# Two-layer conditioned transformer trunk with sparse attention for 256 tokens

A Trainium2 kernel in Tile, and a series of changes to it. Each change is traced through the code, then its result is given.

The kernel runs six phases (feed-forward, mixing, feed-forward, for each of two layers) on two blocks of 128 tokens, with block 0 kept up to `LAG` + 1 items ahead of block 1 by `both`. Weights arrive by DMA into `rawp`, and `pump` splits each one queued in `seq` with `k="w"` into a `whi` and a `wlo` tile; `ring` records which uses of the `NB` slots are finished, by block 1 or by `ada_finish`. Each product with a split weight is three float32r matmuls, in `mm3` or in `joint_gen`, accumulated in one of eight PSUM banks that `take` and `give` pass around. The vector and scalar engines evacuate the banks, update `x`, compute the norms (with GpSimd taking the power in `finish_stats`) and write the next operand into `hThi` and `hTlo`. The code is scheduled by hand: `defer`, `hook` and the generators fix the order of the instructions, and semaphores generated from the tile accesses order the engines.

## The inputs

The reference program's inputs, by name, type and shape:

~~~text
x: float32 [1, 256, 1024]
c: float32 [1, 1024]
positions: int32 [1, 256]
ada_w: float32 [2, 1024, 9216]
ada_b: float32 [2, 9216]
norm_ffn1: float32 [2, 1024]
ffn1_w_in: float32 [2, 1024, 5632]
ffn1_w_out: float32 [2, 2816, 1024]
norm_mix: float32 [2, 1024]
mix_w_in: float32 [2, 1024, 2884]
sgu_w: float32 [2, 4, 128, 128]
sgu_b: float32 [2, 4, 128]
mix_w_out: float32 [2, 1024, 1024]
norm_ffn2: float32 [2, 1024]
ffn2_w_in: float32 [2, 1024, 5632]
ffn2_w_out: float32 [2, 2816, 1024]
final_norm: float32 [1024]
~~~

## The kernel

This version passes the check below. Parts that the changes do not touch are left out, as marked.

~~~python
import math
from contextlib import ExitStack
import concourse.bass as bass
import concourse.tile as tile
from concourse import mybir
from concourse.masks import make_identity
from concourse._compat import with_exitstack
F32 = mybir.dt.float32
F32R = mybir.dt.float32r
I32 = mybir.dt.int32
AF = mybir.ActivationFunctionType
ALU = mybir.AluOpType
AX = mybir.AxisListType
P = 128
D = 1024
KD = D // P
DFF = 2816
KF = DFF // P
DEPTH = 2
EPS = 1e-6
NB = 11
LEADJ = 8
LAG = {"f": 7, "m": 6}
NRAW = 8
HOLD = 3
TAIL = 2
VX = 188
ADA_D = 8
D_EVP = 0
D_V = 0
D_V2 = 0
D_K = 0
D_Q = 0
D_SC = 12
EV_D = 1
TR_D = 3
MA0 = 12
MA1 = 30
NG = 4
GW = D // NG
SJ = D // (2 * GW)
AMIX = 0
PEJ = 4
RED_ACT = 1
SCOL = 3
SPUMP = 0
FA0 = 20
FA1 = 66
NSRAW = 8
NV = 2
GAP = 0
VA1 = 5
VA2 = 1
VA3 = 4
VB1 = 4
VB2 = 1
F0 = 22
F1 = 64
ADA0_ACT = 1
COL_D = 2
YH = 1
TRL = 5
XPOS = 0
WLEAD = 0
U_IT = 7
U_KT = 10
U_QT = 14
U_S = 16
U_PT = 21
U_PV = 25
U_SG = 18
U_SO = 22
U_TA = 23
U_EA = 23
U_V = 23
U_SC = 20
U_PE = 23
U_VA = 16
TKS = 2
U_KE = 9
U_QE = 12
PQ = 1
SQ_D = 1
NEG = -3.0e38
TAKEN = -3.2e38
BIG = 1.0e30
INV_FREQ = [1.0, 0.1939227432012558, 0.03760603070259094, 0.007292664609849453,
# ... lines 88 to 90 left out
PI_IN = 3.1415925
@with_exitstack
def trunk(ctx, tc, x_in, c_in, pos_in, ada_w, ada_b, norm_ffn1, ffn1_w_in, ffn1_w_out,
# ... lines 94 to 96 left out
    V, S, G, T = nc.vector, nc.scalar, nc.gpsimd, nc.tensor
    ctx.enter_context(tc.manual_schedule())
    const = ctx.enter_context(tc.tile_pool(name="const", bufs=1))
    small = ctx.enter_context(tc.tile_pool(name="small", bufs=2))
    rawp = ctx.enter_context(tc.tile_pool(name="rawp", bufs=NRAW))
    hlp = ctx.enter_context(tc.tile_pool(name="hlp", bufs=NB))
    aap = ctx.enter_context(tc.tile_pool(name="aap", bufs=2))
    vecp = ctx.enter_context(tc.tile_pool(name="vecp", bufs=NV))
    bankp = ctx.enter_context(tc.tile_pool(name="bankp", bufs=1, space=bass.MemoryType.PSUM))
    banks = [bankp.tile([P, 512], F32, name=f"bank{i}") for i in range(8)]
    def take():
        return banks.pop(0)
    def give(*ts):
        banks.extend(ts)
    def bcast_row(ap_row, n):
        return bass.AP(tensor=ap_row.tensor, offset=ap_row.offset, ap=[[0, P], [1, n]])
    ident = const.tile([P, P], F32, name="ident")
    make_identity(nc, ident)
    c_raw = const.tile([P, KD], F32, name="c_raw")
    nc.sync.dma_start(c_raw, c_in.rearrange("o (p j) -> (o p) j", p=P))
    ccol = const.tile([P, KD], F32, name="ccol")
    S.activation(ccol, c_raw, AF.Silu)
    negm = const.tile([P, 2 * P], F32, name="negm")
    V.memset(negm, 1.0)
    ones = const.tile([P, P], F32R, name="ones")
    V.tensor_copy(ones, negm[:, :P])
    mhalf = const.tile([P, 16], F32, name="mhalf")[:, :1]
    G.memset(mhalf, -0.5)
    def causal_mask():
        G.memset(negm, 0.0)
        G.affine_select(out=negm, in_=negm, pattern=[[-1, 2 * P]], compare_op=ALU.is_ge, fill=NEG,
                        base=P, channel_multiplier=1)
    posi = const.tile([P, 2], I32, name="posi")
    sbT = const.tile([P, DEPTH, 4], F32, name="sbT")
    cosT = const.tile([P, 2, 16], F32, name="cosT")
    sinT = const.tile([P, 2, 16], F32, name="sinT")
    def load_small():
        for b in range(2):
            G.dma_start(posi[:, b:b + 1], pos_in[:, b * P:(b + 1) * P].rearrange("o p -> p o"))
        for l in range(DEPTH):
            G.dma_start(sbT[:, l, :], sgu_b[l].rearrange("g t -> t g"))
    def rope_tables():
        posf = small.tile([P, 2], F32, name="posf", tag="posf")
        V.tensor_copy(posf, posi)
        yield
        invt = small.tile([P, 8], F32, name="invt", tag="invt")
        for i, f in enumerate(INV_FREQ):
            V.memset(invt[:, i:i + 1], f)
            yield
        for b in range(2):
            V.tensor_scalar(ang[:, b, :], invt, posf[:, b:b + 1], None, op0=ALU.mult)
            yield
        nf = const.tile([P, 2, 8], F32, name="nf")
        ni = const.tile([P, 2, 8], I32, name="ni")
        t2 = const.tile([P, 2, 8], F32, name="t2")
        for m in (2048.0, 1.0):
            V.tensor_scalar(nf, ang, 1.0 / (2 * math.pi * m), None, op0=ALU.mult)
            yield
            V.tensor_copy(ni, nf)
            yield
            V.tensor_copy(nf, ni)
            yield
            for cc in (C1, C2, C3):
                V.scalar_tensor_tensor(ang, nf, -cc * m, ang, op0=ALU.mult, op1=ALU.add)
                yield
        V.tensor_scalar(nf, ang, math.pi, None, op0=ALU.is_gt)
        yield
        V.tensor_scalar(t2, ang, -math.pi, None, op0=ALU.is_lt)
        yield
        V.tensor_tensor(nf, nf, t2, op=ALU.subtract)
        yield
        for cc in (C1, C2, C3):
            V.scalar_tensor_tensor(ang, nf, -cc, ang, op0=ALU.mult, op1=ALU.add)
            yield
        V.tensor_scalar(ang, ang, PI_IN, -PI_IN, op0=ALU.min, op1=ALU.max)
        yield
        S.activation(sinT[:, :, 8:16], ang, AF.Sin)
        yield
        S.activation(sinT[:, :, 0:8], ang, AF.Sin, scale=-1.0)
        yield
        V.scalar_tensor_tensor(t2, ang, -1.0, ang, op0=ALU.mult, op1=ALU.max)
        yield
        V.tensor_scalar(t2, t2, -1.0, math.pi / 2, op0=ALU.mult, op1=ALU.add)
        yield
        S.activation(cosT[:, :, 0:8], t2, AF.Sin)
        yield
        S.activation(cosT[:, :, 8:16], t2, AF.Sin)
        yield
    x = [const.tile([P, D], F32, name=f"x{b}") for b in range(2)]
    xm = [const.tile([P, D], F32, name=f"xm{b}") for b in range(2)]
    cols = const.tile([P, DEPTH, 96], F32, name="cols")
    ab = const.tile([P, DEPTH, 3, 2, KD], F32, name="ab")
    accs = [None]
    hThi = const.tile([P, 2, KD, P], F32R, name="hThi")
    hTlo = const.tile([P, 2, KD, P], F32R, name="hTlo")
    ang = const.tile([P, 2, 8], F32, name="ang")
# ... lines 193 to 195 left out
    def add_w(src, kt, cols):
        seq.append(dict(k="w", src=src, kt=kt, cols=cols))
        n_w[0] += 1
    def add_ada(l, v, kind, scale, gn):
        return [dict(k="a", l=l, v=v, j=j, kind=kind, scale=scale, gn=gn) for j in range(KD)]
    def ffn_units(w_in, w_out):
        u = []
        chunks = [(c, 512) for c in range(0, DFF - 511, 512)]
        chunks.append((len(chunks) * 512, DFF - len(chunks) * 512))
        for c0, w in chunks:
            kt = 1024 // w
# ... lines 207 to 215 left out
    MIX_CHUNKS = [("idx", 2560 - VX, 324 + VX), ("k", 1536, 512), ("q", 1024, 512), ("va", 512, 512),
# ... lines 217 to 240 left out
    def vecs(l, names):
        r = []
        for nm in names:
            kind, i = nm[0], int(nm[1])
            gn = (norm_ffn1, norm_mix, norm_ffn2)[i - 1]
            v = (i - 1) * 3 + {"B": 0, "A": 1, "G": 2}[kind]
            r += add_ada(l, v, kind, 1.0 if i == 2 else 0.5, gn[l])
        return r
# ... lines 249 to 276 left out
    W = []
# ... lines 278 to 283 left out
    def defer(n, fn):
        pend.append([n, fn])
    def item_done():
        run = []
        for p_ in pend:
            p_[0] -= 1
        run = [p_ for p_ in pend if p_[0] <= 0]
        for p_ in run:
            pend.remove(p_)
        for p_ in run:
            p_[1]()
    def flush():
        while pend:
            pend.pop(0)[1]()
    def dma_fill():
        while dp[0] < len(seq):
            e = seq[dp[0]]
            if e["k"] == "s":
                if n_s[0] - n_sd[0] >= NSRAW:
                    break
                n_s[0] += 1
            else:
                if n_r[0] - n_rd[0] >= NRAW:
                    break
                n_r[0] += 1
            if e["k"] == "s":
                t = startp[0].tile([P, D], F32, name="sraw", tag="sraw")
            else:
                t = rawp.tile([P, D], F32, name="raw", tag="raw")
            e["raw"] = t
            if n_x[0] < 2 and n_s[0] == (3, 5)[n_x[0]] or e["k"] == "w" and n_x[0] < 2:
                b = n_x[0]
                nc.sync.dma_start(x[b], x_in[0, b * P:(b + 1) * P, :])
# ... lines 317 to 327 left out
            else:
                l, v, j = e["l"], e["v"], e["j"]
                if j == KD - 1 and e["kind"] == "G":
                    e["vec"] = vecp.tile([P, D], F32, name="vec", tag="vec")
# ... lines 332 to 335 left out
    def ada_finish(e, hi, lo, slot):
        def run():
            t = e["vec"]
            for h in range(2):
                sl = slice(h * 512, h * 512 + 512)
                ps = tp_tile()
                T.matmul(ps, ones, hi[:, sl], start=True, stop=False)
                T.matmul(ps, ones, lo[:, sl], start=False, stop=True)
                V.tensor_tensor(t[:, sl], ps, t[:, sl], op=ALU.add)
                give(ps)
            vec[(e["l"], e["kind"], e["v"] // 3 + 1)] = t
            ring[slot] = True
        return run
    have = set()
    def col_bias(l, i, kind, cs, k0):
        n = cs.shape[-1]
        v = (i - 1) * 3 + (kind == "A")
        bias = cols[:, l, v * KD + k0:v * KD + k0 + n]
        have.add((l, i, kind))
        if kind == "A":
            gn = cols[:, l, 72 + (i - 1) * KD + k0:72 + (i - 1) * KD + k0 + n]
            dst = ab[:, l, i - 1, 0, k0:k0 + n]
            V.scalar_tensor_tensor(dst, cs, 1.0, bias, op0=ALU.add, op1=ALU.add)
            V.tensor_tensor(dst, dst, gn, op=ALU.mult)
        else:
            V.tensor_tensor(ab[:, l, i - 1, 1, k0:k0 + n], cs, bias, op=ALU.add)
    def col_finish(e, acc):
        def run():
            cs = small.tile([P, KD], F32, name="cs", tag="cs")
            def half(h):
                ps = transposes(lambda i: acc[:, (h * 4 + i) * P:(h * 4 + i + 1) * P], 4)
                def red():
                    V.tensor_reduce(cs[:, h * 4:h * 4 + 4], ps.rearrange("p (k t) -> p k t", k=4),
                                    axis=AX.X, op=ALU.add)
                    if h == 1:
                        col_bias(e["l"], e["v"] // 3 + 1, e["kind"], cs, 0)
                evac_later(EV_D, red)
            half(0)
            defer(COL_D, lambda: half(1))
        return run
    def pump(quota=2, force=False):
        dma_fill()
        if hold[0] > 0 and not force:
            return
        while sp[0] < len(seq) and quota > 0:
            e = seq[sp[0]]
            if e["k"] == "s":
# ... lines 383 to 385 left out
                continue
            need = e["k"] == "w" or (e["kind"] == "G" and e["j"] == KD - 1)
            r = len(ring)
            if e["k"] == "w" and not force and len(W) - wcur[0] >= lead[0]:
                break
            if need and r >= NB and not ring[r - NB]:
                assert not force, (r, ring[r - NB:], wcur, [q[0] for q in pend])
                break
            if e["k"] == "a":
                j = e["j"]
                if j == 0:
                    aacc = accs[0] = aap.tile([P, D], F32, name="aacc", tag="aacc")
                    if ADA0_ACT:
                        S.activation(aacc, e["raw"], AF.Copy, scale=ccol[:, 0:1])
                    else:
                        V.tensor_scalar(aacc, e["raw"], ccol[:, 0:1], None, op0=ALU.mult)
                else:
                    aacc = accs[0]
                    V.scalar_tensor_tensor(aacc, e["raw"], ccol[:, j:j + 1], aacc,
                                           op0=ALU.mult, op1=ALU.add)
                if j == KD - 1 and e["kind"] != "G":
                    defer(ADA_D, col_finish(e, aacc))
            if need:
                ring.append(False)
                hi = hlp.tile([P, D], F32R, name="whi", tag="whi")
                lo = hlp.tile([P, D], F32R, name="wlo", tag="wlo")
                if e["k"] == "w":
                    n = e["kt"] * e["cols"]
                    src = e["raw"][:, :n]
                    quota -= 1
                else:
                    n = D
                    src = aacc
                S.activation(hi[:, :n], src, AF.Copy)
                V.tensor_tensor(lo[:, :n], src, hi[:, :n].bitcast(F32), op=ALU.subtract)
                if e["k"] == "w":
                    e["hi"], e["lo"], e["slot"] = hi, lo, r
                    W.append(e)
                else:
                    defer(ADA_D, ada_finish(e, hi, lo, r))
            sp[0] += 1
            n_rd[0] += 1
            dma_fill()
    wcur = [0, 0]
    lead = [NB]
    def next_w(b):
        while wcur[b] >= len(W):
            pump(1, force=True)
        e = W[wcur[b]]
        wcur[b] += 1
        kt, cols = e["kt"], e["cols"]
        n = kt * cols
        return (e["hi"][:, :n].rearrange("p (k c) -> p k c", k=kt),
                e["lo"][:, :n].rearrange("p (k c) -> p k c", k=kt), e["slot"])
    def release(b, w):
        if b == 1:
            ring[w[2]] = True
    def split_T(ps, hi, lo):
        S.activation(hi, ps, AF.Copy)
        V.tensor_tensor(lo, ps, hi.bitcast(F32), op=ALU.subtract)
    def mm3(ps, ahi, alo, whi, wlo, first, last):
        T.matmul(ps, ahi, whi, start=first, stop=False)
        T.matmul(ps, ahi, wlo, start=False, stop=False)
        T.matmul(ps, alo, whi, start=False, stop=last)
    rstd = {}
    HALF = [slice(0, 512), slice(512, 1024)]
    PARTS = [slice(0, 512), slice(512, 768), slice(768, 1024)]
    ssq = {}
    def square(b, sl, first):
        if first:
            ssq[b] = [small.tile([P, 4], F32, name="ss", tag="ss"), 0]
        ss, c = ssq[b]
        S.activation(xm[b][:, sl], x[b][:, sl], AF.Square, accum_out=ss[:, c:c + 1])
        ssq[b][1] += 1
        if ssq[b][1] == 3:
            V.tensor_tensor(ss[:, 0:1], ss[:, 0:1], ss[:, 1:2], op=ALU.add)
    def finish_stats(b):
        ss, n = ssq[b]
        ms = small.tile([P, 1], F32, name="ms", tag="ms")
        V.tensor_scalar(ms, ss[:, 0:1], ss[:, n - 1:n], D * EPS, op0=ALU.add, op1=ALU.add)
        r = small.tile([P, 1], F32, name="rstd", tag="rstd")
        G.tensor_tensor(r, ms, mhalf, op=ALU.pow)
        rstd[b] = r
    def norm_scale(b, h):
        V.tensor_scalar(xm[b][:, HALF[h]], x[b][:, HALF[h]], rstd[b], D ** 0.5, op0=ALU.mult, op1=ALU.mult)
    def norm_T(b, l, i, h):
        assert (l, i, "A") in have and (l, i, "B") in have
        hi, lo = hT[b]
        ps = transposes(lambda q: xm[b][:, (h * 4 + q) * P:(h * 4 + q + 1) * P], 4)
        y = xm[b].rearrange("p (k t) -> p k t", k=KD)
        for q in range(4):
            k = h * 4 + q
            A, B = ab[:, l, i - 1, 0, k:k + 1], ab[:, l, i - 1, 1, k:k + 1]
            if h < YH:
                S.activation(y[:, k, :], ps[:, q * P:(q + 1) * P], AF.Identity, bias=B, scale=A)
            else:
                V.tensor_scalar(y[:, k, :], ps[:, q * P:(q + 1) * P], A, B, op0=ALU.mult, op1=ALU.add)
        give(ps)
        def split():
            sl = slice(h * 4, h * 4 + 4)
            S.activation(hi[:, sl, :], y[:, sl, :], AF.Copy)
            V.tensor_tensor(lo[:, sl, :], y[:, sl, :], hi[:, sl, :].bitcast(F32), op=ALU.subtract)
        return split
    def update(b, l, i, acc, sl):
        V.scalar_tensor_tensor(xm[b][:, sl], acc, 1.0 if i == 2 else 0.5, vec[(l, "G", i)][:, sl],
                               op0=ALU.mult, op1=ALU.mult)
        V.tensor_tensor(x[b][:, sl], x[b][:, sl], xm[b][:, sl], op=ALU.add)
    def final_scale(b, sl):
        V.scalar_tensor_tensor(x[b][:, sl], x[b][:, sl], D ** 0.5, fin_g[0][:, sl], op0=ALU.mult, op1=ALU.mult)
    def after_sub(b, pi):
        if pi + 1 < len(phases):
            _, l2, i2, _ = phases[pi + 1]
            finish_stats(b)
            hold[0] = HOLD
            def fin():
                for h in range(2):
                    norm_scale(b, h)
            def tr():
                for fn in [norm_T(b, l2, i2, h) for h in range(2)]:
                    fn()
            defer(1, fin)
            defer(TRL, tr)
        else:
            finish_stats(b)
            for sl in (HALF if b == 0 else PARTS)[1:]:
                final_scale(b, sl)
            V.tensor_scalar(x[b][:, HALF[0]], x[b][:, HALF[0]], rstd[b], None, op0=ALU.mult)
            nc.sync.dma_start(out[0, b * P:(b + 1) * P, HALF[0]], x[b][:, HALF[0]])
            S.activation(x[b][:, HALF[1]], x[b][:, HALF[1]], AF.Copy, scale=rstd[b])
            S.dma_start(out[0, b * P:(b + 1) * P, HALF[1]], x[b][:, HALF[1]])
    def project(b, pi, n, operand, hook):
        _, l, i, _ = phases[pi]
        final = pi + 1 == len(phases)
        parts = PARTS if final and b == 1 else HALF
        bk = [take() for _ in parts]
        acc = [t[:, :sl.stop - sl.start] for t, sl in zip(bk, parts)]
        def part(k, w, h):
            ahi, alo = operand(k)
            mm3(acc[h], ahi, alo, w[0][:, 0, parts[h]], w[1][:, 0, parts[h]], k == 0, k == n - 1)
        for k in range(n - TAIL):
            w = next_w(b)
            release(b, w)
            for h in range(len(parts)):
                part(k, w, h)
            hook(k)
            yield
        ws = [next_w(b) for _ in range(TAIL)]
        for h, sl in enumerate(parts):
            for i_ in range(TAIL):
                part(n - TAIL + i_, ws[i_], h)
                if h + 1 == len(parts):
                    release(b, ws[i_])
            if h < 2:
                hook(n - TAIL + h)
            update(b, l, i, acc[h], sl)
            give(bk[h])
            if h == 0 and SQ_D and not final:
                defer(SQ_D, lambda b=b, sl=sl: square(b, sl, True))
            else:
                square(b, sl, h == 0)
            if final and h + 1 == len(parts):
                final_scale(b, parts[0])
            if h + 1 == len(parts):
                after_sub(b, pi)
            elif b == 1:
                hold[0] = 1 << 20
            if h != 1 or len(parts) == 2:
                yield
    def ffn_gen(b, pi, env):
        hi, lo = hT[b]
        f = 0
        for c0, w in chunks[:1]:
            kt = 1024 // w
            acc = [take() for _ in range(2)]
            for k0 in range(0, KD, kt):
                for s in range(2):
                    w_ = next_w(b)
                    wh, wl = w_[:2]
                    release(b, w_)
                    for kk in range(kt):
                        k = k0 + kk
                        mm3(acc[s][:, :w], hi[:, k, :], lo[:, k, :], wh[:, kk, :], wl[:, kk, :],
                            k == 0, k == KD - 1)
                    last = k0 + kt == KD and s == 1
                    if last:
                        def ev(acc=acc, f=f, w=w):
                            a = xm[b][:, 512:1024]
                            S.activation(a[:, :w], acc[0][:, :w], AF.Silu)
                            V.tensor_tensor(a[:, :w], a[:, :w], acc[1][:, :w], op=ALU.mult)
                            give(*acc)
                            def tr(n=w // P):
                                aThi, aTlo = env["aThi"], env["aTlo"]
                                ps = transposes(lambda i: a[:, i * P:(i + 1) * P], n)
                                def ev2():
                                    split_T(ps[:, :n * P].rearrange("p (k t) -> p k t", k=n),
                                            aThi[:, f:f + n, b, :], aTlo[:, f:f + n, b, :])
                                evac_later(EV_D, ev2)
                            defer(TR_D, tr)
                        defer(EV_D, ev)
                    yield
            f += w // P
        aThi, aTlo = env["aThi"], env["aTlo"]
        yield from project(b, pi, KF, lambda k: (aThi[:, k, b, :], aTlo[:, k, b, :]), lambda k: None)
    def joint_gen(env):
        aThi, aTlo = env["aThi"], env["aTlo"]
        f = chunks[0][1] // P
        for c0, w in chunks[1:]:
            kt, nj = 1024 // w, w // P
            acc = [take() for _ in range(nj)]
            for k0 in range(0, KD, kt):
                for s in range(2):
# ... lines 597 to 599 left out
                    release(1, w_)
                    last = k0 + kt == KD and s == 1
                    for j in range(nj):
                        o = acc[j][:, s * 256:(s + 1) * 256]
                        sl = slice(j * P, (j + 1) * P)
                        for kk in range(kt):
                            k = k0 + kk
                            ahi, alo = hThi[:, :, k, :], hTlo[:, :, k, :]
                            first = k == 0 and s == 0
                            T.matmul(o, wh[:, kk, sl], ahi, start=first, stop=False,
                                     skip_group_check=True)
                            T.matmul(o, wh[:, kk, sl], alo, start=False, stop=False,
                                     skip_group_check=True)
                            T.matmul(o, wl[:, kk, sl], ahi, start=False, stop=k == KD - 1,
                                     skip_group_check=True)
                    if last:
                        for j in range(nj):
                            a = xm[0][:, j * 256:(j + 1) * 256]
                            S.activation(a, acc[j][:, :256], AF.Silu)
                            V.tensor_tensor(a, a, acc[j][:, 256:], op=ALU.mult)
                            give(acc[j])
                            if j % 2:
                                a2 = xm[0][:, (j - 1) * 256:(j + 1) * 256].rearrange(
                                    "p (f b t) -> p f b t", f=2, b=2)
                                split_T(a2, aThi[:, f + j - 1:f + j + 1], aTlo[:, f + j - 1:f + j + 1])
                    yield
            f += nj
    def rope(t, nh, b, pool):
        v = t.rearrange("p (h d) -> p h d", d=64)
        xr = v[:, :, 0:16]
        t1 = pool.tile([P, 8, 16], F32, name="rt", tag="rt", bufs=1)
        V.tensor_tensor(t1[:, :nh, 0:8], v[:, :, 8:16],
                        sinT[:, b:b + 1, 0:8].to_broadcast([P, nh, 8]), op=ALU.mult)
        V.tensor_tensor(t1[:, :nh, 8:16], v[:, :, 0:8],
                        sinT[:, b:b + 1, 8:16].to_broadcast([P, nh, 8]), op=ALU.mult)
        V.tensor_tensor(xr, xr, cosT[:, b:b + 1, :].to_broadcast([P, nh, 16]), op=ALU.mult)
        V.tensor_tensor(xr, xr, t1[:, :nh], op=ALU.add)
# ... lines 637 to 639 left out
    def tp_tile():
        m = tp_n[0]
        tp_n[0] += 1
        if m - 2 in tp_ev:
            tp_ev.pop(m - 2)()
        t = tp_bank[m] = take()
        return t
    def evac_later(n, fn, tiles=1):
        done = []
        mine = range(tp_n[0] - tiles, tp_n[0])
        def run():
            if not done:
                done.append(1)
                fn()
                give(*[tp_bank.pop(m) for m in mine])
        for m in mine:
            tp_ev[m] = run
# ... lines 657 to 659 left out
    def transposes(src, n):
        ps = tp_tile()
        for i in range(n):
            T.transpose(ps[:, i * P:(i + 1) * P], src(i), ident)
        return ps
    def sgu_prep(l, env):
# ... lines 666 to 669 left out
        wT = const.tile([P, 4, P], F32, name="sguT", tag="sguT")
        def fin():
            ps = transposes(lambda i: wr[:, i, :], 4)
            S.activation(wT.rearrange("p g t -> p (g t)"), ps, AF.Copy)
            give(ps)
        env["sgu_fin"] = fin
        env["sgu_T"] = wT
    def copy(dve, out, src):
        if dve:
            V.tensor_copy(out, src)
        else:
            S.activation(out, src, AF.Copy)
    def mix_gen(b, pi, env):
# ... lines 683 to 690 left out
        def at(u, fn):
            hooks.setdefault(u, []).append(fn)
        st = {}
        def evac_idx():
            acc = st["acc_idx"]
            t = pool.tile([P, 512], F32, name="idx", tag="row", bufs=4)
            S.activation(t[:, 0:320], acc[:, VX:VX + 320], AF.Copy)
            S.activation(t[:, 384:388], acc[:, VX + 320:VX + 324], AF.Copy)
            copy(D_V2, vS[:, b, 512 - VX:512], acc[:, 0:VX])
            give(acc)
            rope(t[:, 0:320], 5, b, pool)
            S.activation(t[:, 320:384], t[:, 256:320], AF.Copy)
            st["idx"] = t
        def tr_idx():
            t = st["idx"]
            st["tp_idx"] = transposes(lambda i: t[:, i * P:(i + 1) * P], 3)
        def ev_idx():
            ps = st["tp_idx"]
            qiT = pool.tile([P, 2, P], F32, name="qiT", tag="qiT", bufs=1)
            S.activation(qiT.rearrange("p a t -> p (a t)"), ps[:, 0:2 * P], AF.Copy)
            S.activation(kiT[:, b * P:(b + 1) * P], ps[:, 2 * P:3 * P], AF.Copy)
            st["qiT"] = qiT
# ... lines 713 to 724 left out
        def relu():
            rl = pool.tile([P, 4, 2 * P], F32, name="rl", tag="big")
            for e in range(2):
                S.activation(rl[:, e::2, :nk], st["lg"][e][:, :, :nk], AF.Relu)
                give(st["lgb"][e])
            st["rl"] = rl
        def score():
            rl, t = st["rl"], st["idx"]
            sc = pool.tile([P, 2 * P], F32, name="score", tag="score")
            st["sc"] = sc[:, :nk]
            prev = negm[:, 2 * P - nk:]
            for h in range(4):
                V.scalar_tensor_tensor(sc[:, :nk], rl[:, h, :nk], t[:, 384 + h:385 + h], prev,
                                       op0=ALU.mult, op1=ALU.add)
                prev = sc[:, :nk]
        def topk(r0, r1):
            sc = st["sc"]
            for r in range(r0, r1):
                m8 = small.tile([P, 8], F32, name="m8", tag="m8")
                V.max(out=m8, in_=sc)
                V.match_replace(out=sc, in_to_replace=m8, in_values=sc, imm_value=TAKEN)
        def mask():
            sc = st["sc"]
            V.scalar_tensor_tensor(sc, sc, TAKEN, negm[:, 2 * P - nk:], op0=ALU.not_equal,
                                   op1=ALU.is_gt)
        def evac_qk(nm):
            t = pool.tile([P, 512], F32, name="row", tag="row", bufs=4)
            if nm == "q":
                S.activation(t, st["acc_q"], AF.Copy, scale=0.125)
            else:
                S.activation(t, st["acc_k"], AF.Copy)
            give(st["acc_" + nm])
            rope(t, 8, b, pool)
            st[nm] = t
        def tr_qk(nm):
            t = st[nm]
            st["tp_" + nm] = transposes(lambda i: t[:, i * P:(i + 1) * P], 4)
        def ev_k():
            copy(D_K, kT[:, :, b * P:(b + 1) * P], st["tp_k"].rearrange("p (a t) -> p a t", a=4))
        def ev_q():
            qT = pool.tile([P, 4, P], F32, name="qT", tag="qT", bufs=1)
            copy(D_Q, qT.rearrange("p a t -> p (a t)"), st["tp_q"])
            st["qT"] = qT
            st["nmx"] = small.tile([P, 8], F32, name="nmx", tag="nmx")
            st["sum"] = small.tile([P, 8], F32, name="sum", tag="sum")
# ... lines 770 to 781 left out
        def s_ev(g):
            sS = pool.tile([P, 4, 2 * P], F32, name="sS", tag="big")
# ... lines 784 to 791 left out
        def soft(g):
            sS, nmx, sm = st["S", g], st["nmx"], st["sum"]
            for hh in range(4):
                h = g * 4 + hh
                S.activation(sS[:, hh, :nk], sS[:, hh, :nk], AF.Exp, bias=nmx[:, h:h + 1],
                             accum_out=sm[:, h:h + 1])
        def recip(g):
            sm = st["sum"]
            V.reciprocal(sm[:, g * 4:g * 4 + 4], sm[:, g * 4:g * 4 + 4])
        def scale_p(g):
            sS, sm = st["S", g], st["sum"]
            for hh in range(4):
                h = g * 4 + hh
                if not D_SC >> (2 * b + g) & 1:
                    S.activation(sS[:, hh, :nk], sS[:, hh, :nk], AF.Copy, scale=sm[:, h:h + 1])
                else:
                    V.tensor_scalar(sS[:, hh, :nk], sS[:, hh, :nk], sm[:, h:h + 1], None, op0=ALU.mult)
        def tr_p(g):
            sS = st["S", g]
            st["tp_P", g] = [transposes(lambda i: sS[:, i, s * P:(s + 1) * P], 4) for s in range(ns)]
        def ev_p(g):
            pt = pool.tile([P, 4, 2, P], F32, name="PT", tag="PT")
            st["PT", g] = pt
            for s in range(ns):
                copy(D_EVP >> (2 * b + g) & 1, pt[:, :, s, :],
                     st["tp_P", g][s].rearrange("p (a t) -> p a t", a=4))
        def evac_v():
            copy(D_V, vS[:, b, :512 - VX], st["acc_v"][:, :512 - VX])
            give(st["acc_v"])
# ... lines 821 to 832 left out
        def evac_att():
            nhi, nlo = st["aout"]
            split_T(st["pv"].rearrange("p (k t) -> p k t", k=4), nhi[:, 4:8, :], nlo[:, 4:8, :])
            give(st["pv"])
        def evac_gelu(nm):
            t = pool.tile([P, 512], F32, name=nm, tag="row", bufs=4)
            S.activation(t, st["acc_" + nm], AF.Gelu)
            give(st["acc_" + nm])
            st[nm] = t
        def sgu_mm():
            va = st["va"]
            ps = take()
            for g in range(4):
                T.matmul(ps[:, g * P:(g + 1) * P], wT[:, g, :], va[:, g * P:(g + 1) * P],
                         start=True, stop=True)
            st["mixed"] = ps
        def sgu_out():
            ps, u = st["mixed"], st["u"]
            for g in range(4):
                sl = slice(g * P, (g + 1) * P)
                V.scalar_tensor_tensor(u[:, sl], ps[:, sl], sbT[:, l, g:g + 1], u[:, sl],
                                       op0=ALU.add, op1=ALU.mult)
            give(ps)
        def tr_a():
            u = st["u"]
            st["tp_a"] = transposes(lambda i: u[:, i * P:(i + 1) * P], 4)
        def ev_a():
            nhi, nlo = hT[b]
            split_T(st["tp_a"].rearrange("p (k t) -> p k t", k=4), nhi[:, 0:4, :], nlo[:, 0:4, :])
            st["aout"] = (nhi, nlo)
        def at_tr(u, tr, ue, ev, tiles=1):
            run = []
            def tr_():
                tr()
                run.append(evac_later(None, ev, tiles))
            at(u, tr_)
            at(ue, lambda: run[0]())
# ... lines 870 to 912 left out
        def operand(j):
            ahi, alo = st["aout"]
            return ahi[:, j, :], alo[:, j, :]
        def hook(j):
            for fn in hooks.get(u_i + j, ()):
                fn()
        yield from project(b, pi, KD, operand, hook)
    sguT = {}
    cbc = {}
    su = {}
    def start_views(g):
        su[g] = []
        for _ in range(KD // SJ):
            while seq[spos[0]]["k"] != "s":
                spos[0] += 1
            e = seq[spos[0]]
            spos[0] += 1
            e["done"] = True
            su[g] += [e["raw"][:, q * 2 * GW:(q + 1) * 2 * GW] for q in range(SJ)]
    def start_pe(g):
        for j in range(PEJ):
            T.matmul(su["dps"][g % 2], su["diag"][:, j, :], su[g][j], start=j == 0, stop=j == PEJ - 1)
    def start_acc(g, n=0):
        acc = su["acc"][:, g % 2 * 512:g % 2 * 512 + 512]
        prev = su["dps"][g % 2]
        for j in range(PEJ, KD):
            V.scalar_tensor_tensor(acc, su[g][j], ccol[:, j:j + 1], prev, op0=ALU.mult, op1=ALU.add)
            prev = acc
            if KD - 1 - j < n:
                pump(1, force=True)
        n_sd[0] += KD // SJ
        if g + 2 >= NG:
            give(su["dps"][g % 2])
    def start_col(g):
        ps = su["cps"] = tp_tile()
        for c in range(4):
            o = g % 2 * 512 + (c + 2) % 4 * P
            T.transpose(ps[:, c * P:(c + 1) * P], su["acc"][:, o:o + P], ident)
    def start_red(g):
        ps = su["cps"]
        cs = small.tile([P, KD], F32, name="cs", tag="cs")
        if RED_ACT:
            for c in range(4):
                S.activation(su["tmp"][:, 0, 0], ps[:, c * P:(c + 1) * P], AF.Copy, accum_out=cs[:, c:c + 1])
        else:
            V.tensor_reduce(cs[:, 0:4], ps.rearrange("p (k t) -> p k t", k=4), axis=AX.X, op=ALU.add)
        give(ps)
        col_bias(0, 1, "A", cs[:, 0:2], 2 * g)
        col_bias(0, 1, "B", cs[:, 2:4], 2 * g)
    def start_hT(g, b):
        xh = su["xhT"]
        for k in (2 * g, 2 * g + 1):
            A, B = ab[:, 0, 0, 0, k:k + 1], ab[:, 0, 0, 1, k:k + 1]
            S.activation(hT[b][0][:, k, :], xh[:, k, b, :], AF.Identity, bias=B, scale=A)
            V.tensor_scalar(su["tmp"][:, k - 2 * g, b, :], xh[:, k, b, :], A, B, op0=ALU.mult, op1=ALU.add)
        V.tensor_tensor(hT[b][1][:, 2 * g:2 * g + 2, :], su["tmp"][:, :, b, :],
                        hT[b][0][:, 2 * g:2 * g + 2, :].bitcast(F32), op=ALU.subtract)
    def start_x(b):
        for h in range(2):
            norm_scale(b, h)
            ps = transposes(lambda q: xm[b][:, (h * 4 + q) * P:(h * 4 + q + 1) * P], 4)
            S.activation(su["xhT"][:, h * 4:h * 4 + 4, b, :], ps.rearrange("p (k t) -> p k t", k=4), AF.Copy)
            give(ps)
    def load_cols(l):
        if l == 0:
            su["rows"] = startp[0].tile([P, DEPTH, P], F32, name="rows", tag="rows", bufs=1)
        r = su["rows"][:96, l, :]
        G.dma_start(r[:72, :], ada_b[l].rearrange("(r c) -> r c", c=P))
        for i, w in enumerate((norm_ffn1, norm_mix, norm_ffn2)):
            G.dma_start(r[72 + i * KD:72 + (i + 1) * KD, :], w[l].rearrange("(r c) -> r c", c=P))
    def col_T(l):
        ps = tp_tile()
        T.transpose(ps[:, :96], su["rows"][:96, l, :], ident[:96, :96])
        S.activation(cols[:, l, :], ps[:, :96], AF.Copy)
        give(ps)
    rope_it = rope_tables()
    fin_g = [None]
    spos = [0]
    def start(item):
        n = 8 // NG
        load_cols(0)
        su["xhT"] = startp[0].tile([P, KD, 2, P], F32, name="xhT", tag="xhT", bufs=1)
        su["tmp"] = startp[0].tile([P, 2, 2, P], F32, name="stmp", tag="stmp", bufs=1)
        su["diag"] = startp[0].tile([P, PEJ, P], F32, name="diag", tag="diag", bufs=1)
        su["acc"] = aap.tile([P, D], F32, name="aacc", tag="aacc")
        su["dps"] = [take() for _ in range(2)]
        dma_fill()
        for j in range(PEJ):
# ... lines 1001 to 1004 left out
        def stats(b):
            for h in range(2):
                square(b, HALF[h], h == 0)
            finish_stats(b)
        stats(0)
# ... lines 1010 to 1018 left out
        for g in range(NG):
            last = g + 1 == NG
            if g == 0 or not AMIX:
                pump(n, force=True)
            if not last:
                start_views(g + 1)
                start_pe(g + 1)
            start_red(g)
            start_hT(g, 0)
            if g == 0 and XPOS == 2:
                stats(1)
                start_x(1)
            start_hT(g, 1)
            if not last:
                start_acc(g + 1, n if AMIX else 0)
            else:
                hold[0] = 0
                pump(SPUMP)
            for q in range(2 * n):
                if q == SCOL and not last:
                    start_col(g + 1)
                item(q // n)
            if SCOL == 2 * n and not last:
                start_col(g + 1)
        col_T(1)
# ... lines 1044 to 1046 left out
    for pi, (kind, l, i, n) in enumerate(phases):
        with ExitStack() as es:
            env = {}
            cnt = [0, 0]
            gens = {}
            def item(b):
                if b not in gens:
                    gens[b] = (ffn_gen if kind == "f" else mix_gen)(b, pi, env)
                next(gens[b])
                cnt[b] += 1
                item_done()
                hold[0] -= 1
                if pi == 0 and cnt[0] > 10:
                    next(rope_it, None)
                pump(PQ)
            if pi == 0:
                with tc.tile_pool(name="startp", bufs=NSRAW) as sp_:
                    startp[0] = sp_
                    start(item)
            env["pool"] = es.enter_context(tc.tile_pool(name=f"ph{pi}", bufs=2))
            one = es.enter_context(tc.tile_pool(name=f"po{pi}", bufs=1))
            if kind == "f":
                env["aThi"] = one.tile([P, KF, 2, P], F32R, name="aThi")
                env["aTlo"] = one.tile([P, KF, 2, P], F32R, name="aTlo")
            else:
                env["kiT"] = one.tile([P, 2 * P], F32, name="kiT")
                env["kT"] = one.tile([P, 4, 2 * P], F32, name="kT")
                env["v"] = one.tile([P, 2, 512], F32, name="vS")
            def both(stop):
                while cnt[1] < stop:
                    if cnt[0] < stop and cnt[0] - cnt[1] <= LAG[kind]:
                        item(0)
                        if pi == len(phases) - 1 and cnt[0] == n - 10:
                            fin_g[0] = vecp.tile([P, D], F32, name="vec", tag="vec")
                            nc.sync.dma_start(fin_g[0], bcast_row(final_norm, D))
                    else:
                        item(1)
            if kind == "f":
                both(n - KF)
                lead[0] = LEADJ
                for q, _ in enumerate(joint_gen(env)):
                    item_done()
                    hold[0] -= 1
                    if pi == 0:
                        next(rope_it, None)
                        next(rope_it, None)
                    pump(2)
                    if i == 1 and q == 4:
                        sgu_prep(l, env)
                        sguT[l] = env["sgu_T"]
                        defer(6, env["sgu_fin"])
                lead[0] = NB
            both(n)
_INS = ['x', 'c', 'positions', 'ada_w', 'ada_b', 'norm_ffn1', 'ffn1_w_in', 'ffn1_w_out',
        'norm_mix', 'mix_w_in', 'sgu_w', 'sgu_b', 'mix_w_out', 'norm_ffn2', 'ffn2_w_in',
        'ffn2_w_out', 'final_norm']
_OUTS = [((1, 256, 1024), 'float32')]
def kernel(**inputs):
    import numpy as _np
    import concourse.bacc as _bacc
    import concourse.tile as _tile
    from concourse import mybir as _mybir
    from concourse.bass_utils import run_bass_kernel_spmd as _run
    nc = _bacc.Bacc("TRN2", target_bir_lowering=False, num_devices=1,
                     dynamic_dma_scratch_size=4096)
    arrays, args = {}, []
    for name in _INS:
        a = _np.ascontiguousarray(inputs[name])
        arrays[f"in_{name}_dram"] = a
        args.append(nc.dram_tensor(f"in_{name}_dram", a.shape, _mybir.dt.from_np(a.dtype),
                                   kind="ExternalInput").ap())
    for i, (shape, dtype) in enumerate(_OUTS):
        dt = _mybir.dt.from_np(_np.dtype(dtype))
        args.append(nc.dram_tensor(f"out_{i}_dram", shape, dt, kind="ExternalOutput").ap())
    with _tile.TileContext(nc) as tc:
        trunk(tc, *args)
    r = _run(nc, [arrays], core_ids=[0])
    return r.results[0]["out_0_dram"]
~~~

## The check

Each version is built for the chip and then run in the instruction-level simulator with its race detector on. The run must end, and the outputs must be finite and agree with the reference within bounds. A version can fail by a data race (a PSUM bank conflict among them), a semaphore race, a deadlock, NaN or inf, wrong values, a read of memory that it has not written, or a refusal by the build. The simulator fills memory that was never written with NaN and refuses most reads of bytes that still belong to an earlier tile. Tile gives a tile its slot at its first write; tiles of one tag take their slots in the order in which the code first writes them, while other ready work may be reordered; a deadlock over slots is found when the kernel is built.

## Change 1, to the kernel above

This one passes the check and is taken as given; some later changes start from it.

~~~diff
--- before.py
+++ after.py
@@ -18,12 +18,12 @@
 KF = DFF // P
 DEPTH = 2
 EPS = 1e-6
-NB = 11
+NB = 10
 LEADJ = 8
-LAG = {"f": 7, "m": 6}
-NRAW = 8
+LAG = 6
+NRAW = 7
 HOLD = 3
-TAIL = 2
+TAIL = 3
 VX = 188
 ADA_D = 8
 D_EVP = 0
@@ -34,7 +34,7 @@
 D_SC = 12
 EV_D = 1
 TR_D = 3
-MA0 = 12
+MA0 = 8
 MA1 = 30
 NG = 4
 GW = D // NG
@@ -52,10 +52,10 @@
 VA1 = 5
 VA2 = 1
 VA3 = 4
-VB1 = 4
-VB2 = 1
-F0 = 22
-F1 = 64
+VB1 = 5
+VB2 = 0
+F0 = 14
+F1 = 62
 ADA0_ACT = 1
 COL_D = 2
 YH = 1
@@ -535,8 +535,11 @@
                 part(n - TAIL + i_, ws[i_], h)
                 if h + 1 == len(parts):
                     release(b, ws[i_])
+                if i_ == 1 and h == 0:
+                    hook(n - TAIL)
+                    yield
             if h < 2:
-                hook(n - TAIL + h)
+                hook(n - TAIL + h + 1)
             update(b, l, i, acc[h], sl)
             give(bk[h])
             if h == 0 and SQ_D and not final:
@@ -1074,7 +1077,7 @@
                 env["v"] = one.tile([P, 2, 512], F32, name="vS")
             def both(stop):
                 while cnt[1] < stop:
-                    if cnt[0] < stop and cnt[0] - cnt[1] <= LAG[kind]:
+                    if cnt[0] < stop and cnt[0] - cnt[1] <= LAG:
                         item(0)
                         if pi == len(phases) - 1 and cnt[0] == n - 10:
                             fin_g[0] = vecp.tile([P, D], F32, name="vec", tag="vec")
~~~

## Change 2, on top of change 1

~~~diff
--- before.py
+++ after.py
@@ -18,10 +18,10 @@
 KF = DFF // P
 DEPTH = 2
 EPS = 1e-6
-NB = 10
+NB = 11
 LEADJ = 8
 LAG = 6
-NRAW = 7
+NRAW = 8
 HOLD = 3
 TAIL = 3
 VX = 188
@@ -58,7 +58,7 @@
 F1 = 62
 ADA0_ACT = 1
 COL_D = 2
-YH = 1
+YH = 2
 TRL = 5
 XPOS = 0
 WLEAD = 0
@@ -443,10 +443,10 @@
     def split_T(ps, hi, lo):
         S.activation(hi, ps, AF.Copy)
         V.tensor_tensor(lo, ps, hi.bitcast(F32), op=ALU.subtract)
-    def mm3(ps, ahi, alo, whi, wlo, first, last):
-        T.matmul(ps, ahi, whi, start=first, stop=False)
-        T.matmul(ps, ahi, wlo, start=False, stop=False)
-        T.matmul(ps, alo, whi, start=False, stop=last)
+    def mm3(ps, ahi, alo, whi, wlo, first, last, **kw):
+        T.matmul(ps, ahi, whi, start=first, stop=False, **kw)
+        T.matmul(ps, ahi, wlo, start=False, stop=False, **kw)
+        T.matmul(ps, alo, whi, start=False, stop=last, **kw)
     rstd = {}
     HALF = [slice(0, 512), slice(512, 1024)]
     PARTS = [slice(0, 512), slice(512, 768), slice(768, 1024)]
@@ -507,7 +507,7 @@
             defer(TRL, tr)
         else:
             finish_stats(b)
-            for sl in (HALF if b == 0 else PARTS)[1:]:
+            for sl in PARTS[1:]:
                 final_scale(b, sl)
             V.tensor_scalar(x[b][:, HALF[0]], x[b][:, HALF[0]], rstd[b], None, op0=ALU.mult)
             nc.sync.dma_start(out[0, b * P:(b + 1) * P, HALF[0]], x[b][:, HALF[0]])
@@ -516,24 +516,23 @@
     def project(b, pi, n, operand, hook):
         _, l, i, _ = phases[pi]
         final = pi + 1 == len(phases)
-        parts = PARTS if final and b == 1 else HALF
-        bk = [take() for _ in parts]
-        acc = [t[:, :sl.stop - sl.start] for t, sl in zip(bk, parts)]
-        def part(k, w, h):
+        bk = [take() for _ in HALF]
+        acc = [bk[0], bk[1][:, :256], bk[1][:, 256:]]
+        def part(k, w, o, sl):
             ahi, alo = operand(k)
-            mm3(acc[h], ahi, alo, w[0][:, 0, parts[h]], w[1][:, 0, parts[h]], k == 0, k == n - 1)
+            mm3(o, ahi, alo, w[0][:, 0, sl], w[1][:, 0, sl], k == 0, k == n - 1, skip_group_check=True)
         for k in range(n - TAIL):
             w = next_w(b)
             release(b, w)
-            for h in range(len(parts)):
-                part(k, w, h)
+            for h in range(2):
+                part(k, w, bk[h], HALF[h])
             hook(k)
             yield
         ws = [next_w(b) for _ in range(TAIL)]
-        for h, sl in enumerate(parts):
+        for h, sl in enumerate(PARTS):
             for i_ in range(TAIL):
-                part(n - TAIL + i_, ws[i_], h)
-                if h + 1 == len(parts):
+                part(n - TAIL + i_, ws[i_], acc[h], sl)
+                if h == 2:
                     release(b, ws[i_])
                 if i_ == 1 and h == 0:
                     hook(n - TAIL)
@@ -541,18 +540,19 @@
             if h < 2:
                 hook(n - TAIL + h + 1)
             update(b, l, i, acc[h], sl)
-            give(bk[h])
+            if h != 1:
+                give(bk[h // 2])
             if h == 0 and SQ_D and not final:
                 defer(SQ_D, lambda b=b, sl=sl: square(b, sl, True))
             else:
                 square(b, sl, h == 0)
-            if final and h + 1 == len(parts):
-                final_scale(b, parts[0])
-            if h + 1 == len(parts):
+            if final and h == 2:
+                final_scale(b, PARTS[0])
+            if h == 2:
                 after_sub(b, pi)
             elif b == 1:
                 hold[0] = 1 << 20
-            if h != 1 or len(parts) == 2:
+            if h != 1:
                 yield
     def ffn_gen(b, pi, env):
         hi, lo = hT[b]
~~~

The change raises `NB`, `NRAW` and `YH`, keeps `LAG` at 6, and makes every `project` accumulate in two banks and finish in the three `PARTS`. Two things are to be checked: whether both halves of `bk[1]` hold complete sums when `update` reads them and before `give` returns the bank, and whether `ssq` receives its three partial sums in order before `finish_stats`.

The loop's `part(k, w, bk[h], HALF[h])` covers all 512 columns of each bank, with `start` only at `k == 0`; `n` is 22 or 8, so that lies before the tail. By the PSUM page of the Trainium skill, every column's bit is then set, and tail matmuls without the flag add, on 256 columns too. `acc[1]` gets its three tail weights before `update` reads it, then `acc[2]` likewise. Dependencies are kept per bank, so the matmuls of `h` 2 wait for the read of `h` 1. `give(bk[h // 2])` returns `bk[1]` only at `h` 2.

`square` for `h` 0 runs at once in the last phase; otherwise `SQ_D` 1 lets `item_done` run it after that item's yield. `h` 1 and 2 follow in the block's next item, filling columns 1 and 2. The third call adds column 1 into 0, and `finish_stats` adds column 2.

Yields remain `n - 3 + 3`, each hook keeps its item and `LAG` is unchanged, so the blocks interleave as in the version it starts from; `ring` and `rawp` only gain slots, and 11 and 8 are the counts that the kernel above fits beside the same scratch. `YH` 2 only moves the second half's scale and bias in `norm_T` from the vector engine to the scalar engine.

Verdict: it passes the check.

Result: the version passed the check.

## Change 3, on top of change 1

~~~diff
--- before.py
+++ after.py
@@ -1110,8 +1110,7 @@
     import concourse.tile as _tile
     from concourse import mybir as _mybir
     from concourse.bass_utils import run_bass_kernel_spmd as _run
-    nc = _bacc.Bacc("TRN2", target_bir_lowering=False, num_devices=1,
-                     dynamic_dma_scratch_size=4096)
+    nc = _bacc.Bacc("TRN2", target_bir_lowering=False, num_devices=1)
     arrays, args = {}, []
     for name in _INS:
         a = _np.ascontiguousarray(inputs[name])
~~~

The change drops `dynamic_dma_scratch_size=4096` from the `Bacc` call, so the default DMA scratch is reserved in SBUF. Two things are to be checked: whether the long-lived pools and `startp` together fit in the SBUF that the default leaves, and whether those same long-lived pools fit beside the `ph` and `po` pools of the largest phase.

The default scratch is 16 KiB of each partition's 224 KiB, as the SBUF page of the Trainium skill gives it, against 4 KiB before: 12 KiB more. The version it starts from has `NB` 10 and `NRAW` 7. A `hlp` slot costs 8 KiB (`whi` and `wlo`) and a `rawp` slot 4 KiB, so scratch, `hlp` and `rawp` take 16 + 80 + 28 = 124 KiB. The kernel above takes 4 + 88 + 32, also 124. `startp` needs 32 KiB of `sraw` and 13 KiB of `rows`, `xhT`, `stmp` and `diag`: 45 KiB in both. It therefore meets exactly the room in which the kernel above places it.

The `with` of `startp` closes before `ph` and `po` open. In a feed-forward phase `aThi` and `aTlo` are 22 KiB each, 44 KiB together; their shapes use `KF` and `P`, which are unchanged. The long-lived total is the same to the byte, so the phase pools also keep the room they had.

`trunk` does not read the scratch size, so the code writes its tiles and instructions in the same order.

Verdict: it passes the check.

Result: the version passed the check.

## Change 4, to the kernel above

~~~diff
--- before.py
+++ after.py
@@ -543,9 +543,9 @@
                 defer(SQ_D, lambda b=b, sl=sl: square(b, sl, True))
             else:
                 square(b, sl, h == 0)
-            if final and h + 1 == len(parts):
-                final_scale(b, parts[0])
-            if h + 1 == len(parts):
+            if final and h == 2:
+                final_scale(b, PARTS[0])
+            if h == 2:
                 after_sub(b, pi)
             elif b == 1:
                 hold[0] = 1 << 20
~~~

In `project` the conditions that call `final_scale` and `after_sub` now test `h == 2` in place of `h + 1 == len(parts)`. Two things are to be checked: whether `after_sub` runs once at the end of every `project` call, whichever of `HALF` and `PARTS` is in `parts`, and whether `hold[0]` comes back down after block 1 sets it to `1 << 20`.

`parts` is `PARTS` only under `final and b == 1`; every other `project` call uses `HALF`. With two entries, `enumerate(parts)` yields `h` 0 and 1, so `h == 2` is never true there. `after_sub` thus runs once in the whole kernel, for block 1 in the last phase. Its `else` branch holds the stores to `out[0, b * P:(b + 1) * P, ...]`. Block 1's call fills rows 128 to 255, and block 0's call, which would fill rows 0 to 127, is gone. The simulator holds NaN in memory never written, so those 128 rows are not finite. On a chip they would keep whatever the buffer held.

`hold[0] = HOLD` sits in `after_sub` too. Block 1 sets `1 << 20` at both values of `h`, and only the decrements by one, in `item` and in the joint loop, lower it. Ordinary pumps return early, but `next_w` calls `pump(1, force=True)`, which passes that test.

A second fault is that `finish_stats`, `norm_scale` and `norm_T` are skipped between phases. That spoils block 1's values, but no value at all reaches block 0's rows, so the finiteness test already fails.

Verdict: it produces NaN or inf.

Result: the version produced NaN or inf.

~~~text
output 0 (1, 256, 1024): relative error nan (under 2e-2 is asked for); farthest at (0, 0, 0): nan for -3.2244277000427246; 131072 of 262144 elements are not finite
~~~
